# A change to a kernel

A Trainium2 kernel in raw Bass. Each change is traced through the code before it is run; then its result is given, and at the end why.

## The inputs

From the reference program:

~~~python
D_MODEL = 1024
BATCH = 1
SEQ = 512
DEPTH = 2
MIX_WIDTH = 2 * D_MODEL
RET_WIDTH = MIX_WIDTH // 4
SSD_WIDTH = MIX_WIDTH // 2
FOX_WIDTH = MIX_WIDTH // 4
RET_HEAD_DIM = 128
RET_HEADS = RET_WIDTH // RET_HEAD_DIM
SSD_HEAD_DIM = 64
SSD_HEADS = SSD_WIDTH // SSD_HEAD_DIM
SSD_GROUPS = 2
SSD_STATE = 128
CONV_K = 4
CONV_DIM = SSD_WIDTH + 2 * SSD_GROUPS * SSD_STATE
FOX_HEAD_DIM = 64
FOX_HEADS = FOX_WIDTH // FOX_HEAD_DIM
CHUNK = 128
Q_BLOCK = 128
ROPE_BASE = 10000.0
EPS = 1e-6
IN_SIZES = (RET_WIDTH, RET_WIDTH, RET_WIDTH, RET_WIDTH,
            CONV_DIM, SSD_HEADS, SSD_WIDTH,
            FOX_WIDTH, FOX_WIDTH, FOX_WIDTH, FOX_WIDTH,
            FOX_HEADS)
N_IN = sum(IN_SIZES)
IN_OFFSETS = tuple(int(v) for v in np.cumsum(IN_SIZES)[:-1])
D_MIX = D_MODEL
D_FF = 2816
NSA_HEADS = 8
NSA_KV_GROUPS = 2
NSA_HEAD_DIM = 64
NSA_GROUP_SIZE = NSA_HEADS // NSA_KV_GROUPS
NSA_OUT = NSA_HEADS * NSA_HEAD_DIM
NSA_KV_DIM = NSA_KV_GROUPS * NSA_HEAD_DIM
def setup_inputs(seed=0):
    out = dict(first_inputs(seed))
    for name, value in second_inputs(seed + 1).items():
        if name != "x":
            out[name + "_2"] = value
    return out
def setup_inputs(seed=0):
    import zlib
    import numpy as np
    out = dict(_drawn_inputs(seed))
    spreads = {}
    factors = {'norm_g': 5.457,
     'conv_b': 6.82,
     'd_skip': 114.6,
     'ssd_norm_g': 8.0,
     'b_forget': 3.563,
     'final_g': 2.686,
     'cmp_pe_2': 5.096,
     'gla_wa2_2': 3.189,
     'gla_ba_2': 8.0,
     'gla_norm_g_2': 7.535}
    for name, (base, spread) in spreads.items():
        noise = np.random.default_rng([zlib.crc32(name.encode()), seed]).standard_normal(out[name].shape)
        drawn = base * np.exp(spread * noise) if base else spread * noise
        out[name] = __import__('jax').numpy.asarray(drawn.astype(out[name].dtype))
    for name, factor in factors.items():
        out[name] = (out[name] * factor).astype(out[name].dtype)
    return out
~~~

## The kernel

This version passes the check below. Parts that the changes do not touch are left out, as marked.

~~~python
from contextlib import ExitStack
import numpy as np
import concourse.bass as bass
from concourse import mybir
from concourse.alu_op_type import AluOpType as ALU
F32 = mybir.dt.float32
F32R = mybir.dt.float32r
I32 = mybir.dt.int32
ACT = mybir.ActivationFunctionType
AX = mybir.AxisListType
P = 128
T = 512
NT = T // P
D = 1024
KD = D // P
DEPTH = 2
UC = 256
UNIT = KD * UC
SLOTS = 2
# ... lines 20 to 26 left out
FH, FD = 8, 64
# ... lines 28 to 30 left out
NH, NG, HD = 8, 2, 64
# ... lines 32 to 50 left out
def split3(ap, a):
    return ap.rearrange("p (a b) -> p a b", a=a)
# ... lines 53 to 56 left out
class Stream:
    def __init__(self, loaded, high, low):
        self.loaded, self.high, self.low = loaded, high, low
        self.units, self.freed = [], []
        self.sent = self.rounded = self.lowered = 0
    def add(self, source, n, sem, value):
        self.units.append((source, n))
        self.freed.append((sem, value))
        return len(self.units) - 1
    def send(self, sp, raw, upto):
        while self.sent < min(upto, len(self.units)):
            u = self.sent
            source, n = self.units[u]
            if u >= SLOTS:
                sp.wait_ge(self.low, u - SLOTS + 1)
            sp.dma_start(raw[:, u % SLOTS, 0:n], source).then_inc(self.loaded[u % SLOTS], 16)
            self.sent += 1
    def round(self, eng, op, raw, parts, upto):
        while self.rounded < min(upto, len(self.units)):
            u = self.rounded
            n = self.units[u][1]
            eng.wait_ge(self.loaded[u % SLOTS], 16 * (u // SLOTS + 1))
            if u >= SLOTS:
                eng.wait_ge(*self.freed[u - SLOTS])
            op(parts[:, u % SLOTS, 0, 0:n], raw[:, u % SLOTS, 0:n]).then_inc(self.high, 1)
            self.rounded += 1
    def lower(self, pool, raw, parts, upto):
        while self.lowered < min(upto, len(self.units)):
            u = self.lowered
            n = self.units[u][1]
            pool.wait_ge(self.high, u + 1)
            pool.tensor_tensor(parts[:, u % SLOTS, 1, 0:n], raw[:, u % SLOTS, 0:n],
                               parts[:, u % SLOTS, 0, 0:n].bitcast(F32), ALU.subtract).then_inc(self.low, 1)
            self.lowered += 1
def build(nc, dr, out):
    ctx = ExitStack()
    with ctx:
# ... lines 94 to 97 left out
        def sem(name):
            s = holder[0].enter_context(nc.semaphore(name))
            scope.append(s)
            return s
# ... lines 102 to 110 left out
        PS = ctx.enter_context(nc.psum_tensor("PS", [P, 8, 512], F32))
        x_all = sb("x_all", KD * T)
        xs_all = sb("x_parts", 2 * KD * T, F32R)
        w_raw = sb("w_raw", SLOTS * UNIT)
        w_parts = sb("w_parts", 2 * SLOTS * UNIT, F32R)
# ... lines 116 to 120 left out
        RAW = split3(w_raw[:, :], SLOTS)
        WP = w_parts[:, :].rearrange("p (s a n) -> p s a n", s=SLOTS, a=2)
# ... lines 123 to 133 left out
        class Arena:
            def __init__(self, name, n):
                phase[0].close()
                phase[0] = ExitStack()
                self.n, self.at = n, 0
                self.t = sb(f"{name}_buffers", n, stack=phase[0])
# ... lines 140 to 156 left out
            holder[0].close()
            holder[0] = ctx
            scope.clear()
        def chain(eng, s):
            n = [0]
            def link(ins):
                n[0] += 1
                ins.then_inc(s, 1)
                eng.wait_ge(s, n[0])
            return link
        begin_phase()
        s_in, s_x = sem("inputs_loaded"), sem("x_loaded")
        s_vc = sem("setup_vector_step")
        s_red = sem("angles_reduced")
        s_sin = sem("sines_ready")
        COS, SIN = spec[:, C1N:C1N + T], spec[:, C1N + T:C1N + 2 * T]
        first = ExitStack()
        m_all = sb("m_all", 16 * T, stack=first)
        mod = sb("mod", 40, stack=first)
        silu_c = mod[:, 32:40]
        F8 = sb("F8", T, stack=first)
        small = sb("small", 516, stack=first)
        M = split3(m_all[:, :], 16)
# ... lines 180 to 209 stand in the diff
            ang, k, r, r2, g = (ar.take(T) for _ in range(5))
            @block.sync
            def _(sp):
                sp.dma_start(cst[:, :], dr["c0"]).then_inc(s_in, 16)
                sp.dma_start(posi, dr["pos"]).then_inc(s_in, 16)
                sp.dma_start(silu_c, dr["c"]).then_inc(s_in, 16)
                sp.dma_start(spec[:, 0:C1N], dr["c1"]).then_inc(s_in, 16)
                ss.load(sp, range(0, NEARLY, 2))
                sp.dma_start(x_all[:, :], dr["x"]).then_inc(s_x, 16)
                sp.wait_ge(s_x, 16)
            @block.tensor
            def _(pe):
                pe.wait_ge(s_sin, 1)
                for u in range(NEARLY):
                    ss.tensor(pe, u)
            @block.vector
            def _(dve):
                link = chain(dve, s_vc)
                dve.wait_ge(s_in, 64)
                link(dve.tensor_copy(ang, posi))
                link(dve.tensor_scalar(ang, ang, const("freq"), None, ALU.mult))
                link(dve.tensor_scalar(k, ang, float(1 / (2 * np.pi)), 12582912.0, ALU.mult, ALU.add))
                link(dve.tensor_scalar(k, k, 12582912.0, None, ALU.subtract))
# ... lines 233 to 245 left out
                ss.vector(dve)
            @block.scalar
            def _(act):
                ss.load(act, (1, 3))
# ... lines 250 to 254 left out
                ss.load(act, (5, 7))
        end_phase()
        def of_layer(name, l, *ix):
            t = dr[name][bass.ds(l, 1)]
# ... lines 259 to 261 left out
        def column_sum(pe, bank, tiles, ready, base=0):
            for n, t in enumerate(tiles):
                pe.wait_ge(ready, base + n + 1)
                last = pe.matmul(PS[:, bank, :], ones, t, start=(n == 0), stop=(n == len(tiles) - 1))
            return last
        class Project:
            def __init__(self, stream, projected, evacuated):
                self.stream, self.projected, self.evacuated = stream, projected, evacuated
                self.jobs = []
            def feature_major(self, source, ncols, tiles, ktiles=KD):
                u = self.stream.add(source, ktiles * ncols, self.projected, len(self.jobs) + len(tiles))
# ... lines 273 to 276 left out
            def token_major(self, source, ncols):
                u = self.stream.add(source, KD * ncols, self.projected, len(self.jobs) + NT)
# ... lines 279 to 282 left out
            def run(self, pe, j, part, ready=None):
# ... lines 284 to 287 left out
                w = [WP[:, u % SLOTS, a, 0:kt * ncols].rearrange("p (k n) -> p k n", k=kt) for a in range(2)]
                for k in range(kt):
                    if ready is not None:
                        pe.wait_ge(ready, k + 1)
                    for n, (a, b) in enumerate(((0, 0), (0, 1), (1, 0))):
                        start, stop = k == 0 and n == 0, k == kt - 1 and n == 2
                        if kind == "f":
                            last = pe.matmul(PS[0:m, j % 2, :], w[a][:, k, c:c + m], part(b, k),
                                             start=start, stop=stop)
                        else:
                            last = pe.matmul(PS[:, j % 2, 0:m], part(a, k)[:, c * P:(c + 1) * P], w[b][:, k, :],
                                             start=start, stop=stop)
                last.then_inc(self.projected, 1)
            def after(self, j, act):
                u = self.jobs[j][0] if j >= 0 else -1
                if j + 1 == len(self.jobs) or self.jobs[j + 1][0] != u:
                    self.stream.round(act, act.copy, RAW, WP, u + 1 + SLOTS)
        tokens = lambda a, k: XS[:, a, k, :]
        class Attention:
            def __init__(self, name, heads, q, kf, vf, rows, buf):
                self.heads, self.q, self.kf, self.vf, self.rows = heads, q, kf, vf, rows
                self.steps = NT * heads
                (self.scored, self.smax, self.prob, self.turned, self.copied, self.weighted,
                 self.taken) = (sem(f"{name}_{x}") for x in (
# ... lines 312 to 326 stand in the diff
                for t in range(i + 1):
                    last = pe.transpose(PS[:, 6 + s % 2, t * P:(t + 1) * P],
# ... lines 329 to 343 stand in the diff
                    self.turn(pe, s)
                    if s + 2 < self.steps:
# ... lines 346 to 355 stand in the diff
                    act.activation(self.p[:, s % 2, 0:n], self.sm[:, s % 2, 0:n], ACT.Exp,
                                   bias=self.nm[:, s:s + 1], scale=-1.0,
# ... lines 358 to 364 stand in the diff
                    dve.tensor_tensor_reduce(self.sm[:, s % 2, 0:n], PS[:, 4 + s % 2, 0:n],
# ... lines 366 to 372 stand in the diff
                    dve.tensor_copy(self.pt[:, s % 2, 0:n], PS[:, 6 + s % 2, 0:n]).then_inc(self.copied, 1)
                maximum(0)
                for s in range(self.steps):
                    if s + 1 < self.steps:
# ... lines 377 to 384 stand in the diff
            projected, evacuated = sem("projected"), sem("evacuated")
            proj = Project(stream, projected, evacuated)
            drl = lambda name, *ix: of_layer(name, l, *ix)
            ada_of = lambda u: dr["w_ada"][bass.ds(l * 12 + u, 1)].rearrange("a p n -> (a p) n")
            two = [(0, P), (P, P)]
            wu = lambda i: drl("w_in", i)
            J = {}
            J["rq"] = [proj.feature_major(wu(i), UC, two) for i in (0, 1)][0]
            J["rk"] = [proj.feature_major(wu(i), UC, two) for i in (2, 3)][0]
            J["rg"] = [proj.feature_major(wu(i), UC, two) for i in (4, 5)][0]
            J["rv"] = [proj.token_major(wu(i), UC) for i in (6, 7)][0]
            end_r = len(stream.units)
            J["dtf"] = proj.feature_major(drl("w_dtf"), P, [(0, P)])
            J["bc"] = [proj.feature_major(wu(i), UC, two) for i in (8, 9)][0]
            J["xs"] = [proj.feature_major(wu(i), UC, two) for i in range(10, 14)][0]
            J["z"] = [proj.token_major(wu(i), UC) for i in range(14, 18)][0]
            end_s = len(stream.units)
            J["fq"] = [proj.feature_major(wu(i), UC, two) for i in (18, 19)][0]
            J["fk"] = [proj.feature_major(wu(i), UC, two) for i in (20, 21)][0]
            J["fv"] = [proj.token_major(wu(i), UC) for i in (22, 23)][0]
            J["fg"] = [proj.token_major(wu(i), UC) for i in (24, 25)][0]
            end_f = len(stream.units)
            J["out"] = [proj.feature_major(drl("w_out", i), P, [(0, P)], ktiles=16) for i in range(8)][0]
# ... lines 408 to 421 left out
            with nc.Block() as block:
# ... lines 423 to 425 left out
                def _(sp):
                    sp.dma_start(par[:, 0:P1N], drl("par1")).then_inc(s_par, 16)
                    stream.send(sp, RAW, SLOTS)
                @block.gpsimd
                def _(pool):
                    stream.lower(pool, RAW, WP, SLOTS)
# ... lines 432 to 435 left out
                def _(act):
# ... lines 437 to 440 left out
                    stream.round(act, act.copy, RAW, WP, SLOTS)
                @block.vector
                def _(dve):
                    link = chain(dve, s_dv)
                    dve.wait_ge(s_par, 16)
                    link(dve.tensor_tensor(msb[:, 0:16], raw_mod, p1("b_ada")[:, 0:16], ALU.add))
                    link(dve.scalar_tensor_tensor(amul, msb[:, 8:16], 1.0, p1("norm_g"), ALU.add, ALU.mult))
                    dve.wait_ge(s_rms, 1)
                    link(dve.reciprocal(rstd[:, :], rms))
# ... lines 450 to 468 left out
            with nc.Block() as block:
# ... lines 470 to 478 left out
                gate = split3(m_all[:, 4 * T:12 * T], 2)
                H = lambda k: M[:, (12 + k) % 16, :]
                jq, jg, jv = J["rq"], J["rg"], J["rv"]
                nj = J["dtf"]
                @block.sync
                def _(sp):
                    for n in range(2):
                        sp.dma_start(gate[:, n, 0:UNIT], ada_of(NEARLY + n)).then_inc(s_gl[n], 16)
                    stream.send(sp, RAW, 4)
                    for n in range(2, NADA - NEARLY):
                        sp.wait_ge(s_gu, n - 1)
                        sp.dma_start(gate[:, n % 2, 0:UNIT], ada_of(NEARLY + n)).then_inc(s_gl[n % 2], 16)
                        stream.send(sp, RAW, 4 + n - 1)
                    stream.send(sp, RAW, end_r + 2 * SLOTS)
                @block.gpsimd
                def _(pool):
                    stream.lower(pool, RAW, WP, end_r + SLOTS)
                @block.tensor
                def _(pe):
                    for j in range(nj):
                        proj.run(pe, j, tokens, s_hl if j == 0 else None)
                        if j in (5, 7, 11, 15):
                            n = (5, 7, 11, 15).index(j)
                            pe.wait_ge(s_gl[n % 2], 16 * (n // 2 + 1))
                            modulation(pe, NEARLY + n, split3(gate[:, n % 2, 0:UNIT], KD)).then_inc(s_gu, 1)
# ... lines 504 to 548 left out
                def _(act):
# ... lines 550 to 556 left out
                    for j in range(nj):
# ... lines 558 to 569 left out
                        else:
                            u, t = divmod(j - jv, NT)
# ... lines 572 to 582 left out
                def _(dve):
# ... lines 584 to 602 left out
                    dve.wait_ge(s_gu, NADA - NEARLY)
# ... lines 604 to 649 left out
            with nc.Block() as block:
# ... lines 651 to 661 left out
                zu = [split3(t, NT) for t in (m_all[:, 8 * T:10 * T], m_all[:, 10 * T:12 * T],
# ... lines 663 to 665 left out
                seg = split3(m_all[:, 12 * T:16 * T], 2)
# ... lines 667 to 673 left out
                Ft = F8[0:FH, :]
# ... lines 675 to 678 left out
                def _(sp):
                    sp.dma_start(sel[0:SH, :], dr["sel"]).then_inc(s_sel, 16)
                    stream.send(sp, RAW, end_s + 2 * SLOTS)
                @block.gpsimd
                def _(pool):
                    pool.memset(pre[:, :, 0:3], 0.0).then_inc(s_pad, 1)
                    stream.lower(pool, RAW, WP, end_s + SLOTS)
                @block.tensor
                def _(pe):
# ... lines 688 to 704 left out
                    for c in range(NT):
                        for b in range(c + 1):
                            last = pe.matmul(PS[0:FH, 6, c * P:(c + 1) * P], lg[:, b, 16:24],
# ... lines 708 to 792 left out
                def _(act):
                    def evacuate(j):
# ... lines 795 to 806 left out
                        else:
                            u, t = divmod(j - jz, NT)
# ... lines 809 to 832 left out
                    act.copy(Ft, PS[0:FH, 6, :]).then_inc(s_smt, 1)
# ... lines 834 to 879 left out
                def _(dve):
# ... lines 881 to 889 left out
                    link(dve.reciprocal(w1, w1))
# ... lines 891 to 922 left out
                    for n in range(4, 12):
                        convolve(n)
                        if n < 8:
                            h = n - 4
                            link(dve.reciprocal(M[:, 12 + h, :], M[:, 12 + h, :]))
# ... lines 928 to 970 left out
                    for s in range(8):
                        c, g = steps[s]
                        if g == 0:
                            scale_x(c)
                            if c < NT - 1:
                                state_input(c)
                        weigh(s)
                        combine(s)
                    dve.wait_ge(evacuated, je)
                    for c in range(NT):
                        for u in range(4):
                            yu = xt[:, c, u * UC:(u + 1) * UC]
                            last = dve.tensor_tensor(yu, yu, zu[u][:, c, :], ALU.mult)
                        last.then_inc(s_yz, 1)
                    dve.wait_ge(s_yz, NT)
                    dve.wait_ge(s_r2, 1)
                    link(dve.reciprocal(rst, rst))
                    for c in range(NT):
                        dve.tensor_scalar(xt[:, c, :], xt[:, c, :], rst[:, c:c + 1], None, ALU.mult).then_inc(s_yn, 1)
            s_aug = sem("fox_bias_rows_loaded")
            s_fb = sem("fox_bias_rows_ready")
            s_fv = sem("fox_vector_step")
# ... lines 993 to 998 stand in the diff
                v, fg = split3(ar.take(4 * T), 4), split3(ar.take(4 * T), 4)
                rinv = ar.take(FH)
                buf = (split3(ar.take(2 * T), 2), split3(ar.take(2 * T), 2), split3(ar.take(2 * T), 2),
                       ar.take(32), ar.take(32))
                att = Attention("fox", FH, q, lambda h: k[:, h, :],
                                lambda h, t: v[:, t, h * FD:(h + 1) * FD], 104, buf)
                jq, jk, jv, jg, je = J["fq"], J["fk"], J["fv"], J["fg"], J["out"]
                @block.sync
# ... lines 1007 to 1013 stand in the diff
                @block.tensor
# ... lines 1015 to 1026 stand in the diff
                            last = pe.transpose(PS[:, 2 + f % 2, i * P:(i + 1) * P], fg[:, i, f * P:(f + 1) * P], ident)
                        last.then_inc(s_ft, 1)
                @block.scalar
                def _(act):
                    for j in range(jq, je):
                        proj.after(j - 1, act)
                        act.wait_ge(projected, j + 1)
                        b = PS[:, j % 2, :]
                        if j < jv:
                            dst, h = (q, j - jq) if j < jk else (k, j - jk)
                            act.copy(dst[0:64, 2 * h, :], b[0:64, :])
                            act.copy(dst[0:64, 2 * h + 1, :], b[64:128, :]).then_inc(evacuated, 1)
                        elif j < jg:
                            u, t = divmod(j - jv, NT)
                            act.copy(v[:, t, u * UC:(u + 1) * UC], b[:, 0:UC]).then_inc(evacuated, 1)
                        else:
                            u, t = divmod(j - jg, NT)
                            act.activation(fg[:, t, u * UC:(u + 1) * UC], b[:, 0:UC], ACT.Silu).then_inc(evacuated, 1)
                    proj.after(je - 1, act)
# ... lines 1046 to 1051 stand in the diff
                    link = chain(dve, s_fv)
                    dve.wait_ge(s_aug, 32)
# ... lines 1054 to 1081 stand in the diff
                @block.tensor
                def _(pe):
# ... lines 1084 to 1092 stand in the diff
                        act.copy(xs16[:, k, :], M[:, k, :]).then_inc(s_mh, 1)
                    for m in range(KD):
                        proj.after(J["out"] + m, act)
                @block.vector
                def _(dve):
                    for k in range(16):
                        dve.wait_ge(s_mh, k + 1)
                        dve.tensor_tensor(low16[:, k, :], M[:, k, :], xs16[:, k, :].bitcast(F32),
                                          ALU.subtract).then_inc(s_ml, 1)
                    for m in range(KD):
                        j = J["out"] + m
# ... lines 1104 to 1110 stand in the diff
        rstd_all = sb("rstd", T)
        class Ahead:
            def __init__(self, name, source):
                self.source = source
                self.loaded, self.high, self.low = (sem(f"{name}_{x}") for x in ("loaded", "rounded", "split"))
            def sync(self, sp):
                sp.dma_start(RAW[:, 0, :], self.source).then_inc(self.loaded, 16)
            def scalar(self, act):
                act.wait_ge(self.loaded, 16)
                act.copy(WP[:, 0, 0, :], RAW[:, 0, :]).then_inc(self.high, 1)
            def gpsimd(self, pool):
                pool.wait_ge(self.high, 1)
                pool.tensor_tensor(WP[:, 0, 1, :], RAW[:, 0, :], WP[:, 0, 0, :].bitcast(F32),
                                   ALU.subtract).then_inc(self.low, 1)
        begin_phase()
        s_g, s_sq, s_ss, s_rms, s_rc, s_xn, s_xh, s_xl = (sem(f"final_{x}") for x in (
            "gain_loaded", "squared", "square_sum", "rms", "reciprocal", "normed", "rounded", "split"))
        ahead = Ahead("first_ffn_unit", dr["w_gu"][0])
        ar = Arena("between", KD * T + T + KD)
        with nc.Block() as block:
            sq = split3(ar.take(KD * T), KD)
            rms = ar.take(T)
            gain = ar.take(KD)
            @block.sync
            def _(sp):
                sp.dma_start(gain, dr["final_g"]).then_inc(s_g, 16)
                sp.dma_start(spec[:, 0:C2N], dr["c2"]).then_inc(s_g, 16)
# ... lines 1138 to 1155 left out
            def _(dve):
                dve.wait_ge(s_rms, 1)
                dve.reciprocal(rms, rms).then_inc(s_rc, 1)
# ... lines 1159 to 1169 left out
        class LayerNorm:
            def __init__(self, name, sq, acc, ready, base, gain, bias):
                self.sq, self.acc, self.rstd, self.ready, self.base = sq, acc, rstd_all[:, :], ready, base
                self.gain, self.bias = gain, bias
                (self.tiles, self.sum, self.centred, self.squared, self.added, self.std, self.inv, self.scaled,
                 self.done, self.high, self.low) = (sem(f"{name}_{x}") for x in (
                     "tiles_added", "sum", "centred", "squared", "square_added", "deviation", "inverse", "scaled", "normed",
                     "rounded", "split"))
            def tensor(self, pe):
                column_sum(pe, 6, [self.acc], self.tiles, KD).then_inc(self.sum, 1)
                for k in range(KD):
                    pe.wait_ge(self.squared, k + 1)
                    pe.matmul(PS[:, 7, :], ones, self.sq[:, k % 2, :], start=(k == 0),
                              stop=(k == KD - 1)).then_inc(self.added, 1)
# ... lines 1184 to 1204 left out
            def vector(self, dve):
                dve.wait_ge(self.sum, 1)
                for k in range(KD):
                    dve.scalar_tensor_tensor(X[:, k, :], PS[:, 6, :], -1.0 / D, X[:, k, :],
                                             ALU.mult, ALU.add).then_inc(self.centred, 1)
                dve.wait_ge(self.std, 1)
                dve.reciprocal(self.rstd, self.rstd).then_inc(self.inv, 1)
                dve.wait_ge(self.inv, 1)
                dve.wait_ge(self.squared, KD)
# ... lines 1214 to 1222 left out
        def feed_forward(l, half, s_par, after, before=None):
# ... lines 1224 to 1237 left out
            gu = lambda u: dr["w_gu"][bass.ds(l * (2 * KF) + (u + half * KF), 1)].rearrange("a p n -> (a p) n")
            dn = dr["w_d"][bass.ds(l, 1)]
            flat = lambda t: t.rearrange("p a t -> p (a t)")
            with nc.Block() as block:
                @block.sync
                def _(sp):
                    if half == 0:
                        sp.dma_start(par[:, 0:P2N], dr["par2"][bass.ds(l, 1)].rearrange("a p n -> (a p) n")).then_inc(s_par, 16)
                    sp.sem_inc(s_lo, 3)
                    sp.sem_inc(s_ld[0], 16)
                    sp.dma_start(RAW[:, 1, :], gu(1)).then_inc(s_ld[1], 16)
                    with sp.Fori(1, KH) as i:
                        for b in range(2):
                            sp.wait_ge(s_lo, i * 2 + (b + 1))
                            sp.dma_start(RAW[:, b, :], gu(i * 2 + b)).then_inc(s_ld[b], 16)
                    with sp.Fori(0, KD) as m:
                        for b in range(2):
                            sp.wait_ge(s_lo, m * 2 + (KF + b + 1))
                            sp.dma_start(RAW[:, b, 0:DN], dn[:, half, bass.ds(m, 1), :, b * DN:(b + 1) * DN]
# ... lines 1257 to 1260 left out
                def _(pool):
                    def lower(b, n, count):
                        pool.wait_ge(s_hi, count)
                        pool.tensor_tensor(WP[:, b, 1, 0:n], RAW[:, b, 0:n], WP[:, b, 0, 0:n].bitcast(F32),
# ... lines 1265 to 1327 left out
                def _(dve):
                    def high(b, n, count, used):
                        dve.wait_ge(s_ld[b], count)
                        dve.wait_ge(s_u, used)
                        dve.tensor_copy(WP[:, b, 0, 0:n], RAW[:, b, 0:n]).then_inc(s_hi, 1)
# ... lines 1333 to 1374 left out
        def mixer_streams(l):
            stream = Stream([sem(f"mix_weights_loaded_{i}") for i in range(SLOTS)], sem("mix_weights_rounded"),
# ... lines 1377 to 1382 left out
            J = {}
# ... lines 1384 to 1387 left out
            end_c = len(stream.units)
            J["u"] = proj.feature_major(wu(4), UC, two)
            J["gr"] = proj.feature_major(wu(6), UC, two)
            end_1 = len(stream.units)
# ... lines 1392 to 1395 left out
            end_2 = len(stream.units)
            J["out"] = [proj.feature_major(drl("w_out2", i), UC, two) for i in range(4)][0]
            return stream, projected, evacuated, proj, J, end_c, end_1, end_2
        class MixerAhead:
            def __init__(self, stream):
                self.stream = stream
            def sync(self, sp):
                self.stream.send(sp, RAW, SLOTS)
            def scalar(self, act):
                self.stream.round(act, act.copy, RAW, WP, SLOTS)
            def gpsimd(self, pool):
                self.stream.lower(pool, RAW, WP, SLOTS)
        def mix_tokens(l, streams, after, before):
# ... lines 1409 to 1465 left out
            with nc.Block() as block:
# ... lines 1467 to 1470 left out
                def _(sp):
                    sp.dma_start(w1[0:64].rearrange("p v l e -> p (v l e)"), drl("w_c1")).then_inc(s_mw, 16)
                    sp.dma_start(sw, drl("w_small")).then_inc(s_mw, 16)
                    stream.send(sp, RAW, end_c + 2 * SLOTS)
                @block.gpsimd
                def _(pool):
                    pool.memset(vbd, 0.0).then_inc(s_zc, 1)
                    pool.memset(kc_[0:64], 0.0).then_inc(s_zc, 1)
                    stream.lower(pool, RAW, WP, end_c + SLOTS)
                @block.tensor
                def _(pe):
# ... lines 1482 to 1485 left out
                    for v in range(2):
                        for l_ in range(CB):
                            a, r = divmod(l_, CS)
# ... lines 1489 to 1535 left out
            with nc.Block() as block:
# ... lines 1537 to 1545 left out
                ss = ar.take(32)
# ... lines 1547 to 1550 left out
                def _(sp):
                    stream.send(sp, RAW, end_1 + 2 * SLOTS)
                @block.gpsimd
                def _(pool):
# ... lines 1555 to 1560 left out
                    stream.lower(pool, RAW, WP, end_1)
# ... lines 1562 to 1577 left out
                    stream.lower(pool, RAW, WP, end_1 + SLOTS)
# ... lines 1579 to 1633 left out
                def _(act):
# ... lines 1635 to 1667 left out
                    act.activation(ss[0:64, :], ss[0:64, :], ACT.Sqrt, bias=EPS, scale=1.0 / GV).then_inc(s_r, 1)
                @block.vector
                def _(dve):
# ... lines 1671 to 1678 left out
                    link(dve.reciprocal(one, one))
# ... lines 1680 to 1718 left out
                    dve.tensor_reduce(ss[0:64, :], osq.rearrange("p c (h v) -> p (c h) v", h=GH), AX.X,
                                      ALU.add).then_inc(s_s2, 1)
                    dve.wait_ge(s_r, 1)
                    link(dve.reciprocal(ss[0:64, :], ss[0:64, :]))
                    o3 = oa.rearrange("p c (h v) -> p (c h) v", h=GH)
                    dve.tensor_tensor(o3, o3, spread(ss[0:64, :], GV), ALU.mult).then_inc(s_n, 1)
# ... lines 1725 to 1728 left out
            s_cs, s_cd, s_ce, s_cn, s_cv, s_ct, s_ctc, s_co, s_cf = (sem("cmpatt_" + x) for x in (
                "scored", "shifted", "exp", "normed", "vector_step", "turned", "turned_copied", "weighted", "added"))
# ... lines 1731 to 1733 left out
            with nc.Block() as block:
                q = split3(ar.take(NH * T), NH)
# ... lines 1736 to 1743 left out
                mx, den, coef = ar.take(8), ar.take(8), ar.take(8)
                tmp = ar.take(T)
                glT = tmp[0:24, :]
                att = [Attention(n, NH, q, (lambda w: lambda h: kk[:, w, h // 4, :])(w),
                                 (lambda w: lambda h, t: v[:, t, w * P + (h // 4) * HD:w * P + (h // 4 + 1) * HD])(w),
                                 64, buf) for w, n in enumerate(("selected", "window"))]
                jl, jq, jk, jv, je = J["gl"], J["nq"], J["k"], J["v"], J["out"]
                @block.sync
                def _(sp):
                    stream.send(sp, RAW, end_2 + 2 * SLOTS)
                @block.gpsimd
                def _(pool):
                    stream.lower(pool, RAW, WP, end_2 + SLOTS)
                @block.tensor
                def _(pe):
                    for j in range(jl, jk):
                        proj.run(pe, j, tokens)
                        if j == jq:
                            pe.wait_ge(evacuated, jq)
# ... lines 1763 to 1767 left out
                    for i in range(NT):
                        if i >= 2:
                            pe.wait_ge(s_cd, i - 1)
                        for h in range(NH):
# ... lines 1772 to 1797 left out
                    for a in att:
# ... lines 1799 to 1809 left out
                def _(act):
                    def evacuate_heads(j):
# ... lines 1812 to 1814 left out
                        if j < jq:
                            ins = act.activation(glT, bk[0:24, :], ACT.Sigmoid)
                        elif j < jv:
                            d = (lambda h: q[0:64, 2 * (j - jq) + h, :]) if j < jk else (lambda h: kk[0:64, j - jk, h, :])
# ... lines 1819 to 1835 left out
                    for a in att:
# ... lines 1837 to 1841 left out
                def _(dve):
# ... lines 1843 to 1846 left out
                    add = split3(const("cmpadd", C2, spec), 4)
                    keep = split3(const("cmpmul", C2, spec), 4)
                    for i in range(NT):
                        dve.wait_ge(s_cs, i + 1)
                        p3 = split3(pc[:, i, :], NH)
                        link(dve.tensor_tensor(p3, split3(PS[:, 4 + i % 2, 0:256], NH), repeat(add[:, i, :], NH), ALU.add))
                        link(dve.tensor_reduce(mx, p3, AX.X, ALU.max))
                        dve.tensor_tensor(p3, p3, spread(mx, 32), ALU.subtract).then_inc(s_cd, 1)
                        dve.wait_ge(s_cd, i + 1)
                    for i in range(NT):
                        dve.wait_ge(s_ce, i + 1)
                        p3 = split3(pc[:, i, :], NH)
                        link(dve.tensor_tensor(p3, p3, repeat(keep[:, i, :], NH), ALU.mult))
                        link(dve.tensor_reduce(den, p3, AX.X, ALU.add))
                        link(dve.tensor_scalar(den, den, 1e-30, None, ALU.max))
                        link(dve.reciprocal(den, den))
                        dve.tensor_tensor(p3, p3, spread(den, 32), ALU.mult).then_inc(s_cn, 1)
                        dve.wait_ge(s_cn, i + 1)
                    for i in range(NT):
                        dve.wait_ge(s_co, i + 1)
                        dve.wait_ge(s_gc, 1)
                        dve.tensor_tensor(split3(otok[:, i, :], NH), split3(PS[:, 2 + i % 2, :], NH),
# ... lines 1869 to 1882 stand in the diff
                    for w in range(2):
                        att[w].vector(dve, finish_of(w))
                    dve.sem_inc(s_os, 1)
            s_mh, s_ml = sem("mix_rounded"), sem("mix_split")
            ar = Arena("mix_output", 3 * T)
            with nc.Block() as block:
                sq, acc = split3(ar.take(2 * T), 2), ar.take(T)
                ln = LayerNorm("mix_norm", sq, acc, evacuated, J["out"], p2("ln_g")[:, 8:16], p2("ln_b")[:, 8:16])
                @block.sync
                def _(sp):
                    stream.send(sp, RAW, len(stream.units))
                    sp.wait_ge(stream.low, len(stream.units))
                    after.sync(sp)
                @block.gpsimd
                def _(pool):
                    stream.lower(pool, RAW, WP, len(stream.units))
                    after.gpsimd(pool)
                @block.tensor
                def _(pe):
                    for j in range(J["out"], J["out"] + KD):
                        proj.run(pe, j, tokens, s_ml if j == J["out"] else None)
                    ln.tensor(pe)
                @block.scalar
# ... lines 1906 to 1914 left out
                def _(dve):
                    for k in range(KD):
                        dve.wait_ge(s_mh, k + 1)
                        dve.tensor_tensor(XS[:, 1, k, :], M[:, k, :], XS[:, 0, k, :].bitcast(F32),
                                          ALU.subtract).then_inc(s_ml, 1)
# ... lines 1920 to 1931 left out
        def second_layer(l):
            s_par = sem("parameters2_loaded")
            first_of = lambda u: dr["w_gu"][bass.ds(l * (2 * KF) + u, 1)].rearrange("a p n -> (a p) n")
# ... lines 1935 to 1946 left out
def constants():
# ... lines 1948 to 1966 left out
    for n, w in enumerate((2, 4, 8, 16)):
        a, r = divmod(n, 2)
# ... lines 1969 to 1977 left out
    aug_q, aug_k = np.zeros((40, FH, T), f), np.zeros((40, FH, T), f)
    for h in range(FH):
# ... lines 1980 to 1982 left out
def layout(a):
    def units(w, cols, n):
        L, K, _ = w.shape
        w = w[:, :, cols].reshape(L, K // P, P, len(cols) // n, n)
        return np.ascontiguousarray(w.transpose(0, 3, 2, 1, 4)).reshape(L, len(cols) // n, P, -1)
    def padded(w, cols):
        w = np.concatenate([w[:, :, cols], np.zeros((DEPTH, D, P - len(cols)), np.float32)], axis=2)
        return units(w, np.arange(P), P)[:, 0]
# ... lines 1991 to 1999 left out
    ada = units(a["w_ada"], r(0, 3072), UC).reshape(DEPTH * 12, P, UNIT)
    d = dict(w_ada=np.concatenate([ada, np.zeros((8, P, UNIT), np.float32)]), w_in=units(a["w_in"], cols, UC),
             w_dtf=padded(a["w_in"], np.concatenate([r(dt, 16), r(fr, 8)])),
             w_out=units(a["w_out"], r(0, D), P))
# ... lines 2004 to 2016 left out
    d["w_in2"] = units(w, cols, UC)
    d["w_ga"] = padded(w, r(ga, 16))
    d["w_gl"] = padded(w, r(gl, 24))
    d["w_out2"] = units(a["w_out_2"], r(0, D), UC)
    wg, wu = (a[n].reshape(2 * DEPTH, D, FF) for n in ("ffn_wg_2", "ffn_wu_2"))
    gu = np.stack([units(wg, r(0, FF), P), units(wu, r(0, FF), P)], axis=3)
    d["w_gu"] = np.concatenate([gu.reshape(2 * DEPTH * KF, P, 2 * D), np.zeros((1, P, 2 * D), np.float32)])
    d["w_d"] = units(a["ffn_wd_2"].reshape(2 * DEPTH, FF, D), r(0, D), P).reshape(DEPTH, 2, KD, P, FF)
# ... lines 2025 to 2028 left out
    for n in range(4):
        t, q = divmod(n, 2)
# ... lines 2031 to 2037 left out
def kernel(**inputs):
# ... lines 2039 to 2043 left out
    dr = {k: nc.dram_tensor(f"in_{k}", v.shape, mybir.dt.from_np(v.dtype), kind="ExternalInput").ap()
          for k, v in arrays.items()}
    out = nc.dram_tensor("out", (P, KD * T), F32, kind="ExternalOutput").ap()
    build(nc, dr, out)
# ... lines 2048 to 2050 left out
~~~

## The check

Each version is built for the chip and then run in the instruction-level simulator with its race detector on. The run must end, and the outputs must be finite and agree with the reference within bounds. A version can fail by a data race, a semaphore race, a deadlock, NaN or inf, wrong values, a read of memory that it has not written, or a refusal by the build. The simulator fills memory that was never written with NaN and refuses most reads of bytes that still belong to an earlier tile.

## Change 1, to the kernel above

~~~diff
--- before.py
+++ after.py
@@ -180,30 +180,32 @@
         raw_mod = small[:, 500:516]
         NADA, NEARLY = 12, 8
         ada = split3(m_all[:, :], 4)
-        def modulation(pe, u, w):
+        def modulation(pe, u, w, bank=7):
             for j in range(2):
                 c = 2 * u + j
                 for k in range(KD):
-                    last = pe.matmul(PS[:, 7, c:c + 1], w[:, k, j * P:(j + 1) * P],
+                    last = pe.matmul(PS[:, bank, c:c + 1], w[:, k, j * P:(j + 1) * P],
                                      silu_c[:, k:k + 1], start=(k == 0), stop=(k == KD - 1))
             return last
         class ShiftAndScale:
-            def __init__(self, name, source):
-                self.source = source
-                self.loaded = [sem(f"{name}_loaded_{i}") for i in range(4)]
+            def __init__(self, name, source, ring, bank):
+                self.source, self.ring, self.bank = source, ring, bank
+                self.loaded = [sem(f"{name}_loaded_{i}") for i in range(len(ring))]
                 self.used, self.taken = sem(f"{name}_used"), sem(f"{name}_taken")
             def load(self, eng, units):
+                n = len(self.ring)
                 for u in units:
-                    if u >= 4:
-                        eng.wait_ge(self.used, u - 3)
-                    eng.dma_start(ada[:, u % 4, :], self.source(u)).then_inc(self.loaded[u % 4], 16)
+                    if u >= n:
+                        eng.wait_ge(self.used, u - n + 1)
+                    eng.dma_start(self.ring[u % n], self.source(u)).then_inc(self.loaded[u % n], 16)
             def tensor(self, pe, u):
-                pe.wait_ge(self.loaded[u % 4], 16 * (u // 4 + 1))
-                modulation(pe, u, split3(ada[:, u % 4, :], KD)).then_inc(self.used, 1)
+                n = len(self.ring)
+                pe.wait_ge(self.loaded[u % n], 16 * (u // n + 1))
+                modulation(pe, u, split3(self.ring[u % n], KD), self.bank).then_inc(self.used, 1)
             def vector(self, dve):
                 dve.wait_ge(self.used, NEARLY)
-                dve.tensor_copy(raw_mod, PS[:, 7, 0:16]).then_inc(self.taken, 1)
-        ss = ShiftAndScale("first_ada", lambda u: dr["w_ada"][u])
+                dve.tensor_copy(raw_mod, PS[:, self.bank, 0:16]).then_inc(self.taken, 1)
+        ss = ShiftAndScale("first_ada", lambda u: dr["w_ada"][u], [ada[:, i, :] for i in range(4)], 7)
         ar = Arena("setup", 6 * T)
         with nc.Block() as block:
             posi = ar.take(T).bitcast(I32)
@@ -312,15 +314,18 @@
                      "scored", "max_taken", "probabilities", "turned", "turned_copied", "weighted",
                      "output_taken"))
                 self.sm, self.p, self.pt, self.nm, self.rs = buf
+            def place(self, s):
+                o, h = divmod(s, self.heads)
+                return o, NT - 1 - o, h
             def score(self, pe, s):
-                i, h = divmod(s, self.heads)
+                _, i, h = self.place(s)
                 n = (i + 1) * P
                 if s >= 2:
                     pe.wait_ge(self.smax, s - 1)
                 pe.matmul(PS[:, 4 + s % 2, 0:n], self.q[0:self.rows, h, i * P:(i + 1) * P],
                           self.kf(h)[0:self.rows, 0:n], start=True, stop=True).then_inc(self.scored, 1)
             def turn(self, pe, s):
-                i = s // self.heads
+                _, i, _ = self.place(s)
                 pe.wait_ge(self.prob, s + 1)
                 if s >= 2:
                     pe.wait_ge(self.copied, s - 1)
@@ -329,15 +334,15 @@
                                         self.p[:, s % 2, t * P:(t + 1) * P], ident)
                 last.then_inc(self.turned, 1)
             def weigh(self, pe, s):
-                i, h = divmod(s, self.heads)
+                o, i, h = self.place(s)
                 pe.wait_ge(self.copied, s + 1)
-                if h == 0 and i >= 2:
-                    pe.wait_ge(self.taken, i - 1)
+                if h == 0 and o >= 2:
+                    pe.wait_ge(self.taken, o - 1)
                 for t in range(i + 1):
                     last = pe.matmul(PS[:, i % 2, h * FD:(h + 1) * FD], self.pt[:, s % 2, t * P:(t + 1) * P],
                                      self.vf(h, t), start=(t == 0), stop=(t == i))
                 last.then_inc(self.weighted, 1)
-            def tensor(self, pe):
+            def tensor(self, pe, extra=None, ss=None):
                 self.score(pe, 0)
                 self.score(pe, 1)
                 for s in range(self.steps):
@@ -346,10 +351,12 @@
                         self.score(pe, s + 2)
                     if s >= 1:
                         self.weigh(pe, s - 1)
+                    if extra and s in extra:
+                        ss.tensor(pe, extra[s])
                 self.weigh(pe, self.steps - 1)
             def scalar(self, act):
                 for s in range(self.steps):
-                    n = (s // self.heads + 1) * P
+                    n = (NT - s // self.heads) * P
                     act.wait_ge(self.smax, s + 1)
                     if s >= 2:
                         act.wait_ge(self.turned, s - 1)
@@ -358,7 +365,7 @@
                                    accum_out=self.rs[:, s:s + 1]).then_inc(self.prob, 1)
             def vector(self, dve, finish):
                 def maximum(s):
-                    n = (s // self.heads + 1) * P
+                    n = (NT - s // self.heads) * P
                     dve.wait_ge(self.scored, s + 1)
                     if s >= 2:
                         dve.wait_ge(self.prob, s - 1)
@@ -366,7 +373,7 @@
                                              const("causal")[:, T - n:T], -(FD ** -0.5), 3.0e38,
                                              ALU.add, ALU.min, self.nm[:, s:s + 1]).then_inc(self.smax, 1)
                 def copy(s):
-                    n = (s // self.heads + 1) * P
+                    n = (NT - s // self.heads) * P
                     dve.wait_ge(self.turned, s + 1)
                     if s >= 2:
                         dve.wait_ge(self.weighted, s - 1)
@@ -377,8 +384,8 @@
                         maximum(s + 1)
                     copy(s)
                     if s % self.heads == 1 and s > self.heads:
-                        finish(s // self.heads - 1)
-                finish(NT - 1)
+                        finish(s // self.heads - 1, NT - s // self.heads)
+                finish(NT - 1, 0)
         def first_layer(l):
             stream = Stream([sem(f"weights_loaded_{i}") for i in range(SLOTS)], sem("weights_rounded"),
                             sem("weights_lowered"))
@@ -993,6 +1000,7 @@
             s_fx = sem("fox_tile_ready")
             s_ft = sem("fox_output_turned")
             s_fe = sem("fox_output_copied")
+            ss = ShiftAndScale("ada", lambda u: ada_of(NADA + u), [m_all[:, 12 * T:16 * T]], 3)
             ar = Arena("fox", 15500)
             with nc.Block() as block:
                 q, k = split3(ar.take(FH * T), FH), split3(ar.take(FH * T), FH)
@@ -1007,7 +1015,11 @@
                 def _(sp):
                     sp.dma_start(q[64:104, :, :], dr["aug_q"].rearrange("p (h t) -> p h t", h=FH)).then_inc(s_aug, 16)
                     sp.dma_start(k[64:104, :, :], dr["aug_k"].rearrange("p (h t) -> p h t", h=FH)).then_inc(s_aug, 16)
+                    for n in range(4):
+                        ss.load(sp, (n,))
+                        stream.send(sp, RAW, end_s + 2 * SLOTS + 2 * n + 2)
                     stream.send(sp, RAW, end_f + 2 * SLOTS)
+                    ss.load(sp, range(4, NEARLY))
                 @block.gpsimd
                 def _(pool):
                     stream.lower(pool, RAW, WP, end_f + SLOTS)
@@ -1015,12 +1027,15 @@
                 def _(pe):
                     for j in range(jq, je):
                         proj.run(pe, j, tokens)
+                        if j in (jq + 3, jq + 6, jq + 9, jq + 13):
+                            ss.tensor(pe, (jq + 3, jq + 6, jq + 9, jq + 13).index(j))
                     pe.wait_ge(evacuated, je)
                     pe.wait_ge(s_fb, 2)
-                    att.tensor(pe)
+                    att.tensor(pe, {4: 4, 11: 5, 18: 6, 26: 7}, ss)
                     for f in range(NT):
                         if f == 0:
                             pe.wait_ge(s_fx, NT)
+                            pe.wait_ge(ss.taken, 1)
                         if f >= 2:
                             pe.wait_ge(s_fe, f - 1)
                         for i in range(NT):
@@ -1046,6 +1061,8 @@
                     att.scalar(act)
                     for f in range(NT):
                         act.wait_ge(s_ft, f + 1)
+                        if f == 0:
+                            act.wait_ge(ss.used, NEARLY)
                         act.copy(M[:, 12 + f, :], PS[:, 2 + f % 2, :]).then_inc(s_fe, 1)
                 @block.vector
                 def _(dve):
@@ -1054,28 +1071,25 @@
                     dve.tensor_scalar(q[96:104, :, :], repeat(F8[0:FH, :], FH), FD ** 0.5, None,
                                       ALU.mult).then_inc(s_fb, 1)
                     dve.tensor_copy(k[64:72, :, :], repeat(F8[0:FH, :], FH)).then_inc(s_fb, 1)
-                    def finish(i):
-                        dve.wait_ge(att.weighted, FH * (i + 1))
-                        dve.wait_ge(att.prob, FH * (i + 1))
-                        link(dve.reciprocal(rinv, att.rs[:, FH * i:FH * (i + 1)]))
+                    def finish(o, i):
+                        dve.wait_ge(att.weighted, FH * (o + 1))
+                        dve.wait_ge(att.prob, FH * (o + 1))
+                        link(dve.reciprocal(rinv, att.rs[:, FH * o:FH * (o + 1)]))
                         g = split3(fg[:, i, :], FH)
                         link(dve.tensor_tensor(g, g, spread(rinv, FD), ALU.mult))
                         dve.tensor_tensor(g, g, split3(PS[:, i % 2, :], FH), ALU.mult).then_inc(att.taken, 1)
-                        dve.wait_ge(att.taken, i + 1)
+                        dve.wait_ge(att.taken, o + 1)
                     att.vector(dve, finish)
+                    ss.vector(dve)
                     dve.sem_inc(s_fx, NT)
             s_mh, s_ml = sem("mixed_rounded"), sem("mixed_split")
-            ss = ShiftAndScale("ada", lambda u: ada_of(NADA + u))
             ar = Arena("output", 1)
             xs16 = xs_all[:, :].rearrange("p (k t) -> p k t", k=16)
             low16 = ar.parts("mixed_low", 16 * T).rearrange("p (k t) -> p k t", k=16)
             with nc.Block() as block:
                 @block.sync
                 def _(sp):
-                    sp.wait_ge(s_ml, 16)
-                    for m in range(4):
-                        ss.load(sp, (2 * m, 2 * m + 1))
-                        stream.send(sp, RAW, end_f + 2 * SLOTS + m + 1)
+                    stream.send(sp, RAW, len(stream.units))
                 @block.gpsimd
                 def _(pool):
                     stream.lower(pool, RAW, WP, len(stream.units))
@@ -1084,9 +1098,6 @@
                     for j in range(J["out"], J["out"] + KD):
                         proj.run(pe, j, lambda a, k: (low16 if a else xs16)[:, k, :],
                                  s_ml if j == J["out"] else None)
-                        if j > J["out"]:
-                            ss.tensor(pe, j - J["out"] - 1)
-                    ss.tensor(pe, NEARLY - 1)
                 @block.scalar
                 def _(act):
                     for k in range(16):
@@ -1104,7 +1115,6 @@
                         dve.wait_ge(projected, j + 1)
                         dve.scalar_tensor_tensor(X[:, m, :], PS[:, j % 2, :], mod[:, 16 + m:17 + m], X[:, m, :],
                                                  ALU.mult, ALU.add).then_inc(evacuated, 1)
-                    ss.vector(dve)
         layers(first_layer)
         phase[0].close()
         first.close()
@@ -1869,14 +1879,14 @@
                                           spread(gates[:, i, :, 0], HD), ALU.mult).then_inc(s_cf, 1)
                     def finish_of(w):
                         a = att[w]
-                        def finish(i):
-                            dve.wait_ge(a.weighted, NH * (i + 1))
-                            dve.wait_ge(a.prob, NH * (i + 1))
-                            link(dve.reciprocal(coef, a.rs[:, NH * i:NH * (i + 1)]))
+                        def finish(o, i):
+                            dve.wait_ge(a.weighted, NH * (o + 1))
+                            dve.wait_ge(a.prob, NH * (o + 1))
+                            link(dve.reciprocal(coef, a.rs[:, NH * o:NH * (o + 1)]))
                             link(dve.tensor_tensor(coef, coef, gates[:, i, :, w + 1], ALU.mult))
                             dve.tensor_tensor(split3(tmp, NH), split3(PS[:, i % 2, :], NH), spread(coef, HD),
                                               ALU.mult).then_inc(a.taken, 1)
-                            dve.wait_ge(a.taken, i + 1)
+                            dve.wait_ge(a.taken, o + 1)
                             link(dve.tensor_tensor(otok[:, i, :], otok[:, i, :], tmp, ALU.add))
                         return finish
                     dve.wait_ge(s_cf, NT)
~~~

### Trace

1. The diff, hunk by hunk.
 - `modulation` gains `bank=7`. `ShiftAndScale` gains `ring` and `bank`, with `loaded` semaphores per ring entry. `first_ada` gets four `ada` slots and bank 7.
 - `Attention.place` reverses the query tile: o = s // heads, i = NT-1-o. `score`, `turn`, `weigh`, `scalar`, `maximum`, `copy` and `finish` follow it (banks 0/1, 4/5, 6/7).
 - `Attention.tensor` takes `extra` and `ss`.
 - Fox block: a new `ss` with one slot `m_all[:, 12 * T:16 * T]` and bank 3. SP interleaves `ss.load` with `stream.send`. PE runs `ss.tensor` after jobs jq+3, +6, +9, +13 and after steps 4, 11, 18, 26. There are new waits on `ss.taken` and `ss.used`, and `ss.vector` moves here.
 - Output block: `ss` is removed on SP, PE and DVE, along with `sp.wait_ge(s_ml, 16)`.
 - The mixer's `finish` takes (o, i).

2. `first_ada`. With n = 4, `eng.wait_ge(self.used, u - n + 1)` is u-3, as before; slots and counts are `16 * (u // 4 + 1)`. Bank 7 is passed explicitly, and the later `modulation(pe, NEARLY + n, ...)` defaults to 7. Nothing changes there.

3. Reversed attention, heads = 8, NT = 4. Step 0 gives o=0, i=3, n=512. Step 8 gives o=1, i=2, n=384. Step 31 gives o=3, i=0, n=128.
 - `(NT - s // self.heads) * P` gives 512, 384, 128 for the same steps, so writers and readers of `sm`, `p` and `pt` agree.
 - The mask slice is `T-n:T`, matched to n.
 - `finish(s // self.heads - 1, NT - s // self.heads)` at s=9 is (0, 3); at s=25 it is (2, 1); the last is (3, 0). In each, i = 3-o.
 - `rs` is indexed by step and read as `FH * o:FH * (o + 1)`.

4. Do banks 0/1 collide under `weigh`? o = 0,1,2,3 uses banks 1,0,1,0. At o=2, `pe.wait_ge(self.taken, o - 1)` asks for 1, which is o=0's release of bank 1. At o=3 it asks for 2, the release of bank 0. The first use follows `pe.wait_ge(evacuated, je)` in fox. In the mixer, the second attention's first `weigh` needs its own `copied`, which DVE raises only after the first attention's last `finish`. The lines before the mixer's attention loop are left out, so its v readiness is not shown.

5. The one-slot ring. The slot is 4*512 = 2048 columns, and UNIT = 8*256 = 2048, so the shape fits. With n=1, `ss.load(u)` for u>=1 waits `used >= u`, and `ss.tensor(u)` waits `loaded[0] >= 16 * (u + 1)`. One DMA is in flight at a time on that semaphore, so its count is exact. `act.wait_ge(ss.used, NEARLY)` guards the copies into `M[:, 12 + f, :]`.

6. Bank 3 holds columns 0 to 15. Projections use 0/1, scores 4/5, turns 6/7, the final transposes 2/3. Each column's k group finishes before the next begins, so the Trainium skill's rule that a first matmul clears the bank's written-bits costs nothing here: finished data is kept. `pe.wait_ge(ss.taken, 1)` orders DVE's read before the transposes write bank 3.

7. Do SP's interleaved waits and PE's interleaved `ss.tensor` form a cycle? Let e = `end_s`.
 - Units: fq is e, e+1; fk is e+2, e+3; fv is e+4, e+5; fg is e+6, e+7; out begins at e+8. `end_f` = e+8.
 - Jobs, from two tiles per feature unit and NT=4 per token unit: e has jq+0..1, e+1 has 2..3, e+2 has 4..5, e+3 has 6..7, e+4 has 8..11, e+5 has 12..15, e+6 has 16..19, e+7 has 20..23.
 - The SSD block has sent up to `end_s + 2 * SLOTS` = e+4, so the next unit is e+4.
 - Sending u waits `low >= u - 1`, so unit u-2 has been lowered. Lowering u-2 waits for its rounding, which waits `self.freed[u - SLOTS]` of that unit: the last job of unit u-4.

8. SP trip n=0: `load(0)` goes out at once. The send limit is e+4+0+2 = e+6, so e+4 needs unit e's jobs (through jq+1) and e+5 needs e+1's (through jq+3). PE runs job jq+3 before `ss.tensor(0)`, whose load is already issued. This trip ends.
 Trip n=1: `load(1)` waits used >= 1, raised after jq+3. The limit is e+8: e+6 needs jobs through jq+5, e+7 through jq+7. PE's `ss.tensor(1)` after jq+6 has its load already, so job jq+7 follows. This trip ends too.

9. Trip n=2: `load(2)` waits used >= 2, raised after jq+6, and goes out; PE's `ss.tensor(2)` after jq+9 proceeds. The limit is e+4+4+2 = e+10, so SP sends e+8 and e+9.
 - e+8 needs unit e+6 lowered, hence jobs through jq+11 done. PE reaches those.
 - e+9 needs `low >= e+8`, hence unit e+7 lowered. Its rounding needs `freed[e+5]`, `projected` = jq+16, so job jq+15 must be done. ACT also calls that round only through `proj.after(jq+15)`.
 - PE, after job jq+13, runs `ss.tensor(3)`, which waits `loaded[0] >= 64`. That is raised only by `load(3)`, the first line of SP's trip n=3, behind the send of e+9.

10. Can anything else raise either side? Only SP issues `ss.load` in this block, and SP is held on its own wait. Jobs jq+14 and jq+15 lie behind PE's wait in program order. Rounding ahead is capped: after jq+11 (unit e+4), `u + 1 + SLOTS` stops at unit e+6. Pool waits on `high` for e+7. So SP waits on Pool, Pool on ACT, ACT on PE, and PE on SP. No DMA timing changes this.

11. Remaining places. `extra` at steps 4, 11, 18, 26 would be fed by `ss.load(sp, range(4, NEARLY))` after a send limit of e+12, which needs only jobs through jq+23; no cycle there. In the output block the removed `s_ml` wait guarded loads into `m_all` that are gone, and PE keeps `s_ml` as its `ready`. `raw_mod` is written earlier; its printed use is the next layer's start.

12. Weighing: the reversal, bank 3 and the ring guards hold on the printed lines. The cycle of steps 9 and 10 is met on every schedule in the first fox block. The forecast is that the run stops there, with PE after job jq+13 waiting for the fourth modulation unit.

Verdict before the run: it deadlocks (chance of passing: 4 in 100).

### Result

The version deadlocked.

~~~text
DeadlockException: Deadlock detected!
simulate(): machine quiescent with 50 timeline(s) still parked — deadlock:
  core 0 I-10777: parked on SemWait { wait: SyncWait { sync_type: semaphore, id: 114, ant_name: Some("weights_lowered"), wait_mode: sem_ge_imm, wait_value: Some(27), wait_reg: None }, receive_overhead_ns: 0 }
  core 0 I-3398: parked on SemWait { wait: SyncWait { sync_type: semaphore, id: 113, ant_name: Some("weights_rounded"), wait_mode: sem_ge_imm, wait_value: Some(27), wait_reg: None }, receive_overhead_ns: 35 }
  core 0 I-3821: parked on SemWait { wait: SyncWait { sync_type: semaphore, id: 189, ant_name: Some("ada_loaded_0"), wait_mode: sem_ge_imm, wait_value: Some(64), wait_reg: None }, receive_overhead_ns: 29 }
[cut]
~~~

## Trying a fix

Step 9 found it: with e = `end_s` = 19, `weights_lowered` 27 is SP's wait for unit 28 (e+9), `weights_rounded` 27 Pool's for unit 26, `ada_loaded_0` 64 PE's for `load(3)`. Trip 2 must stop after e+8, so `load(3)` precedes e+9.

~~~diff
--- before.py
+++ after.py
@@ -1018,5 +1018,5 @@
                     for n in range(4):
                         ss.load(sp, (n,))
-                        stream.send(sp, RAW, end_s + 2 * SLOTS + 2 * n + 2)
+                        stream.send(sp, RAW, end_s + 2 * SLOTS + 2 * n + 1)
                     stream.send(sp, RAW, end_f + 2 * SLOTS)
                     ss.load(sp, range(4, NEARLY))
~~~

Trip 2 now ends with e+8, which needs only jobs through jq+11; `load(3)` follows before PE's wait after jq+13. Trips 0 and 1 need jobs through jq+1 and jq+5, before the PE waits they feed. Trip 3 and the final send still reach e+12, so later counts stand. Slots and guards are unchanged. The remaining risk is a race or value fault in the reversed attention or mixer's left-out lines, hidden by the deadlock. Chance of passing: 85 in 100.

The patched version passed the check.

The run confirms that the check ends and passes with the lower limit; the patched version was not run on a chip. It cures the fault: no wait is removed. Units e+5, e+7 and e+9 now go out behind `load(1)`, `load(2)` and `load(3)`, although only trip n=2 needed it. By the same trace, moving PE's call from jq+13 to jq+15 would mend it too; that was not run.

## Why change 1 failed

The rule comes from the code: each engine runs its own list in order, and a wait holds everything behind it. Before the change, the fox block had no modulation loads on SP and no modulation waits on PE, so its projection jobs could always go on to free the units that SP's sends needed. A chip would hang too, since the same waits can never be met; the Trainium skill's page on debugging hangs lists unsatisfiable semaphore waits as a cause.

The trace in hindsight. The forecast was right, by the real cause. Step 9 decided it, and step 10 showed that no other engine breaks the circle; both hold. The result settles the question that step 7 raised about SP's interleaved waits. Step 10's link through ACT is not in the printed part of the message, but follows from `proj.after`. Step 4 left the mixer's v readiness open because of left-out lines; the patched version, which leaves those lines alone, passed.

To carry over. When one stream's loads are interleaved with another stream's sends on one queue, work out for each consumer call which jobs the sends ahead of its load need finished, and check that the consuming engine runs those jobs before that call.
